# A change to a kernel

A Trainium2 kernel in raw Bass. Each change is traced through the code before it is run; then its result is given, and at the end why.

## The inputs

From the reference program:

~~~python
D_MODEL = 1024
BATCH = 1
SEQ = 256
DEPTH = 2
CHUNK = 64
Q_BLOCK = 128
LN_EPS = 1e-5
DEEPNORM_ALPHA = (2 * DEPTH) ** 0.25
DEEPNORM_BETA = (8 * DEPTH) ** -0.25
D_FF = 2816
FFN_RES = 0.5
H_A = 8
HD_A = 64
ROT_A = HD_A // 4
ROPE_THETA = 500000.0
A_W = H_A * 2 * HD_A
H_B = 16
P_B = 64
D_INNER = H_B * P_B
G_B = 2
N_B = 128
CONV_B = 4
CONV_DIM = D_INNER + 2 * G_B * N_B
H_C = 16
HD_C = 64
C_W = H_C * HD_C
N_BRANCH = 3
BR_W = 1024
_SEGMENTS = (A_W, A_W, A_W, D_INNER, CONV_DIM, H_B, C_W, C_W, C_W, N_BRANCH * D_MODEL)
SPLIT_POINTS = tuple(int(v) for v in np.cumsum(_SEGMENTS)[:-1])
N_IN = int(sum(_SEGMENTS))
DEPTH_2 = 1
D_MIX = D_MODEL
HEAD_DIM = 64
GDN_HEADS = (D_MIX // 2) // HEAD_DIM
GDN_WIDTH = GDN_HEADS * HEAD_DIM
CONV_K = 4
SWA_Q_HEADS = (D_MIX // 2) // HEAD_DIM
SWA_KV_HEADS = 2
SWA_GROUP = SWA_Q_HEADS // SWA_KV_HEADS
SWA_Q_WIDTH = SWA_Q_HEADS * HEAD_DIM
SWA_KV_WIDTH = SWA_KV_HEADS * HEAD_DIM
WINDOW = 128
BLOCK = 128
N_GROUPS = 4
def setup_inputs(seed=0):
    out = dict(first_inputs(seed))
    for name, value in second_inputs(seed + 1).items():
        if name != "x":
            out[name + "_2"] = value
    return out
def setup_inputs(seed=0):
    import zlib
    import numpy as np
    out = dict(_drawn_inputs(seed))
    spreads = {}
    factors = {'gate_bias': 8.0,
     'diff_lambda': 3.077,
     'diff_subln_g': 8.0,
     'ssm_conv_b': 7.289,
     'ssm_D': 8.0,
     'ssm_norm_g': 8.0,
     'b_ada_2': 4.749,
     'gdn_out_norm_2': 3.968,
     'q_norm_2': 8.0,
     'k_norm_2': 8.0,
     'sinks_2': 64.0,
     'b_group_2': 24.557,
     'b_router_2': 27.769}
    for name, (base, spread) in spreads.items():
        noise = np.random.default_rng([zlib.crc32(name.encode()), seed]).standard_normal(out[name].shape)
        drawn = base * np.exp(spread * noise) if base else spread * noise
        out[name] = jnp.asarray(drawn.astype(out[name].dtype))
    for name, factor in factors.items():
        out[name] = (out[name] * factor).astype(out[name].dtype)
    return out
~~~

## The kernel

This version passes the check below. Parts that the changes do not touch are left out, as marked.

~~~python
from contextlib import ExitStack
import numpy as np
import concourse.bass as bass
from concourse import mybir
F32 = mybir.dt.float32
F32R = mybir.dt.float32r
I32 = mybir.dt.int32
ACT = mybir.ActivationFunctionType
ALU = mybir.AluOpType
AX = mybir.AxisListType
P = 128
TT = 2
TOK = P * TT
D = 1024
KT = D // P
# ... lines 16 to 24 left out
HA, HDA, ROT_A = 8, 64, 16
HB, PB, GB, NB, CONV = 16, 64, 2, 128, 4
CONV_DIM = HB * PB + 2 * GB * NB
CT = CONV_DIM // P
HC, HDC = 16, 64
# ... lines 30 to 33 left out
H2, HD2, KV2 = 8, 64, 2
G2W = H2 * HD2
# ... lines 36 to 38 left out
LEVELS = 7
# ... lines 40 to 55 left out
CONSTS = {}
def shape_constants():
    p = np.arange(P)[:, None]
    j = np.arange(P)[None, :]
    parts = [
        ("ident", p == j),
        ("ones", np.ones((P, P))),
        ("upto", p <= j),
        ("from_", p >= j),
        ("chunk_add", np.where(j // 64 <= p // 64, 0, NEG)),
        ("stick_add", np.concatenate([np.where(p < j, 0, NEG), 0 * (p + j), np.where(p < j, 0, NEG)], 1)),
        ("causal_add", np.where(j <= p, 0, NEG)),
        ("window_add", np.where(j > p, 0, NEG)),
# ... lines 69 to 74 stand in the diff
    for name, f in (("cos_a", np.cos), ("sin_a", np.sin)):
        t = f(ang.astype(np.float32)).astype(np.float32).reshape(TT, P, half)
        parts.append((name, t.transpose(1, 0, 2).reshape(P, TT * half)))
    h2 = HD2 // 2
    inv2 = np.power(np.float32(10000.0), -np.arange(h2, dtype=np.float32) / np.float32(h2))
    parts.append(("inv_freq", np.broadcast_to(inv2.astype(np.float32), (P, h2))))
    li = [0.8 - 0.6 * np.exp(-0.3 * l) for l in range(LAYERS)]
    parts.append(("lam_init", np.broadcast_to(np.array(li, np.float32), (P, LAYERS))))
    parts.append(("one_minus_lam", np.broadcast_to(1.0 - np.array(li), (P, LAYERS))))
    parts.append(("minus_half", np.full((P, 64), -0.5)))
    at, cols = 0, []
    for name, a in parts:
        a = np.asarray(a, np.float32)
        CONSTS[name] = (at, a.shape[1])
# ... lines 89 to 91 left out
SHAPE_CONSTANTS = shape_constants()
def build(nc, A, out, stop=99):
# ... lines 94 to 100 left out
    def sem(name):
        return ctx.enter_context(nc.semaphore(name))
    consts = sb("consts", [P, SHAPE_CONSTANTS.shape[1]])
# ... lines 104 to 114 left out
    merged = sb("merged", [P, TT, D])
    m1 = sb("m1", [P, 6144])
    work = sb("work", [P, 16384])
    vecs = sb("vecs", [P, 1536])
    ps = ctx.enter_context(nc.psum_tensor("ps", [P, 8, 512], F32))
    def const(name, rows=P):
        at, n = CONSTS[name]
        return consts[0:rows, at:at + n]
    ident = const("ident")
    def view(t, at, *dims):
        n = int(np.prod(dims))
        names = " ".join(f"d{i}" for i in range(len(dims)))
        return t[:, at:at + n].rearrange(f"p ({names}) -> p {names}", **{f"d{i}": d for i, d in enumerate(dims)})
    m2, m3, m4 = work[:, 0:6144], work[:, 6144:8192], work[:, 8192:11264]
    br = view(work, 11264, TT, D)
    scratch = work[:, 13312:15360]
# ... lines 131 to 134 left out
    xT_work = over("xT_work", [P, KT * TOK], "xT_hi", dt=F32)
    def bc(ap, shape):
        return ap.to_broadcast(shape) if not isinstance(shape, int) else ap.to_broadcast([shape])
# ... lines 138 to 154 left out
    class Block:
# ... lines 156 to 164 left out
        def split(self, q):
# ... lines 166 to 193 left out
    def carry(eng):
        eng.sem_inc(carried, 1)
    def leave(eng, phase):
        eng.drain()
        eng.sem_inc(phase_left, 1)
        eng.wait_ge(phase_left, phase * 4 + 4)
        carry(eng)
    def load_halves(sp, b, lo, hi, dst):
        sp.wait_ge(wide_split, b.may_load)
        sp.dma_start(dst[0], lo).then_inc(wide_full[b.slot], 16)
        sp.dma_start(dst[1], hi).then_inc(wide_full[b.slot], 16)
# ... lines 205 to 210 left out
    def round_block(act, b, n=512):
        act.wait_ge(wide_full[b.slot], b.landed)
        act.wait_ge(blk, b.may_split)
        for q in range(4):
            nc.scalar.copy(b.hi[:, 2 * q:2 * q + 2, 0:n], b.tile[:, 2 * q:2 * q + 2, 0:n]).then_inc(wide_rounded, 1)
    def rest_of_block(dve, b, n=512):
        for q in range(4):
            k = slice(2 * q, 2 * q + 2)
            dve.wait_ge(wide_rounded, b.rounded(q))
            nc.vector.tensor_tensor(b.lo[:, k, 0:n], b.tile[:, k, 0:n], b.hi[:, k, 0:n], ALU.subtract).then_inc(wide_split, 1)
# ... lines 221 to 224 left out
    def products(pe, bank, stat, t, b, n=512, start=True):
        for k in range(KT):
            if t == 0 and k % 2 == 0:
                pe.wait_ge(wide_split, b.split(k // 2))
# ... lines 229 to 231 left out
    class ToFeatures:
# ... lines 233 to 242 left out
        def act(self, act, l):
            for kp in range(4):
                act.wait_ge(feat_turned, turn(l, self.nth, kp))
                nc.scalar.copy(self.dst[0][:, 2 * kp:2 * kp + 2, :], view_bank(kp, 2, TOK)).then_inc(feat_rounded, 1)
# ... lines 247 to 251 left out
    def view_bank(b, *dims):
        names = " ".join(f"d{i}" for i in range(len(dims)))
        n = int(np.prod(dims))
        return ps[:, b, 0:n].rearrange(f"p ({names}) -> p {names}", **{f"d{i}": d for i, d in enumerate(dims)})
# ... lines 256 to 261 left out
    class Gated:
# ... lines 263 to 275 left out
        def pe(self, pe, l):
# ... lines 277 to 291 left out
            def down_products(i, c):
                b, d, n = self.blocks(l, i, c)
                pe.wait_ge(down_split, d.split)
                for t in range(TT):
                    pe.wait_ge(hidT_done, n + t + 3)
                    for half in range(2):
                        cols = slice(half * 512, (half + 1) * 512)
# ... lines 299 to 311 left out
        def act(self, act, l):
            def split(i, c):
# ... lines 314 to 330 left out
        def dve(self, dve, l):
            def split(i, c):
# ... lines 333 to 356 left out
    class Norm:
# ... lines 358 to 363 left out
        def dve(self, dve, l):
            st, mv = view(small, 0, TT, 2, 6), view(small, 24, TT, 2)
# ... lines 366 to 399 left out
    class Project:
# ... lines 401 to 422 left out
        def copy(self, eng, op, l, part, c):
            kind, w, col, n, dst = self.blocks[c]
            eng.wait_ge(blk, Block(l, 0, self.q + c).done(part))
            bank = 2 * (c % 2) + part
            src = ps[:, bank:bank + 1, 0:n] if kind == "tok" else view_bank(bank, 2, TOK)
            op(dst(part), src).then_inc(copied[part], 1)
# ... lines 429 to 444 left out
    class DiffAttention:
# ... lines 446 to 451 left out
        w_turned, wT_done = sem("a_w_turned"), sem("a_wT")
        out_done, out_copied = sem("a_out"), sem("a_out_copied")
# ... lines 454 to 456 left out
        qT, kT = ([view(scratch, 1024 * e + 512 * j, 2, TOK)[0:HDA] for e in range(2)] for j in range(2))
        sm = [m2[:, 768 * e:768 * e + 768] for e in range(2)]
        w = [m2[:, 1536 + 384 * e:1920 + 384 * e] for e in range(2)]
        wT = [view(m2, 2304 + 384 * e, 3, P) for e in range(2)]
        st = m2[:, 3072:3136]
# ... lines 462 to 483 left out
        def pe(self, pe, l):
            with pe.Fori(0, HA // 2) as i:
# ... lines 486 to 510 left out
                for e in range(2):
# ... lines 512 to 514 left out
                    wT, v = self.wT[e], self.v[e]
# ... lines 516 to 543 left out
        def dve(self, dve, l):
            V, st = nc.vector, self.st
# ... lines 546 to 605 left out
            heads = br[:].rearrange("p t (h e) -> p (t h) e", e=P)
# ... lines 607 to 620 left out
    class Merge:
# ... lines 622 to 658 left out
        def dve(self, dve, l):
# ... lines 660 to 662 left out
            for c in range(2):
                cols = slice(c * 512, (c + 1) * 512)
                for t in range(TT):
                    dve.wait_ge(blk, blocks[2 * c].done(t))
                    dve.wait_ge(gate_done, l * 12 + (self.nth * 4 + 2 * c + t + 1))
                    dst = merged[:, t, cols] if self.nth == 0 else self.gates[:, t, :]
# ... lines 669 to 678 left out
    class StickBreaking:
# ... lines 680 to 682 left out
        out_done, ready = sem("c_out"), sem("c_ready")
# ... lines 684 to 697 left out
        def pe(self, pe, l):
            with pe.Fori(0, HC // 4) as i:
# ... lines 700 to 715 left out
                for g in range(2):
                    pe.wait_ge(self.v_staged, n + (g + 1))
                    pe.wait_ge(self.weighed, n + (g + 1))
                    for e in range(2):
                        cols = slice(e * HDC, (e + 1) * HDC)
# ... lines 721 to 770 left out
    def convolve(dve, dst, src, weight, bias=None):
# ... lines 772 to 783 left out
    class Scan:
# ... lines 785 to 787 left out
        cum, turned, xs_done, cb = sem("b_cum"), sem("b_turned"), sem("b_xs"), sem("b_cb")
        table_done, staged, spread, seg = sem("b_table"), sem("b_staged"), sem("b_spread"), sem("b_seg")
        exped, weighed, out_done, copied = sem("b_exped"), sem("b_weighed"), sem("b_out"), sem("b_copied")
        ready = sem("b_ready")
        QUADS = HB // 4
# ... lines 793 to 796 left out
        conv = view(m2, 0, CT, TOK)
# ... lines 798 to 801 left out
        tab = view(small, 64, 5, HB)
        st = small[:, 144:208]
        s_tab = view(vecs, 1200, 5, 4)
# ... lines 805 to 828 left out
        def pe(self, pe, l):
# ... lines 830 to 849 left out
            with pe.Fori(0, self.QUADS) as i:
# ... lines 851 to 857 left out
                for h in range(4):
                    cols = slice(h * PB, (h + 1) * PB)
# ... lines 860 to 892 left out
        def dve(self, dve, l):
# ... lines 894 to 920 left out
                V.tensor_tensor(o3[:, 0:3:2, :], c3[:, 0:3:2, :], bc(const("upto").unsqueeze(1), [P, 2, P]), ALU.mult)
# ... lines 922 to 924 left out
            with dve.Fori(0, self.QUADS) as i:
                n = l * self.QUADS + i
                dve.wait_ge(self.spread, n + 1)
                for h in range(4):
                    cols = slice(h * P, (h + 1) * P)
# ... lines 930 to 948 left out
            V.tensor_scalar(self.st[:, 4:8], self.st[:, 0:4], float(GB) / D, LN_EPS, ALU.mult, ALU.add).then_inc(pow_asked, 1)
# ... lines 950 to 953 left out
            V.tensor_tensor(br[:], br[:], bc(self.norm_g.unsqueeze(1), [P, TT, D]), ALU.mult).then_inc(self.ready, 1)
# ... lines 955 to 991 left out
    diff, stick, scan = DiffAttention(), StickBreaking(), Scan()
# ... lines 993 to 1016 left out
    def load_second(pool):
# ... lines 1018 to 1022 left out
        for dst, name in ((a_log2, "a_log_2"), (dt_bias2, "dt_bias_2"), (out_norm2, "gdn_out_norm_2"), (q_norm2, "q_norm_2"),
                          (k_norm2, "k_norm_2"), (sinks2, "sinks_2"), (router_b[:, 0:GROUPS], "b_group_2"), (router_b[:, GROUPS:], "b_router_2")):
            pool.dma_start(dst, A[name].partition_broadcast(P)).then_inc(cols_par, 16)
        for dst, name in ((router_w[:, :, 0:GROUPS], "w_group_2"), (router_w[:, :, GROUPS:], "w_router_2")):
            pool.dma_start(dst, A[name].rearrange("z (k p) n -> p (z k) n", p=P)).then_inc(cols_par, 16)
        for t in range(TT):
            pool.dma_start(pos_i[:, t:t + 1], A["positions_2"][:, t * P:(t + 1) * P].rearrange("b p -> p b")).then_inc(cols_par, 16)
        for g in range(2):
            at = (2 + 3 * g) * D
            pool.dma_start(gates2[:, g, :], A["b_ada_2"][:, at:at + D].partition_broadcast(P)).then_inc(cols_par, 16)
    COLS_PAR = 16 * 14
    class Modulation:
# ... lines 1035 to 1040 left out
        def pe(self, pe, l):
            pe.wait_ge(rows_par, 64)
            carry(pe)
            pe.transpose(ps[:, 7, 0:72], rows2, ident[0:72, 0:72]).then_inc(self.turned, 1)
            pe.wait_ge(self.c_done, 2)
            carry(pe)
            with pe.Fori(0, 2) as i:
                for c in range(6):
                    b = Block(L2, i * 3, Q_ADA + c)
                    pe.wait_ge(self.used, i * 6 + (c + 1))
                    for k in range(KT):
                        if k % 2 == 0:
                            pe.wait_ge(wide_split, b.split(k // 2))
# ... lines 1054 to 1056 left out
        def act(self, act, l):
# ... lines 1058 to 1061 left out
            act.sem_inc(self.c_done, 1)
# ... lines 1063 to 1065 left out
        def dve(self, dve, l):
# ... lines 1067 to 1070 left out
            V.tensor_tensor(c_parts[1][:], cols2[:, 0:KT], c_parts[0][:], ALU.subtract).then_inc(self.c_done, 1)
            dve.wait_ge(cols_par, COLS_PAR)
            carry(dve)
            def use(i, c):
                dve.wait_ge(blk, Block(L2, i * 3, Q_ADA + c).done(1))
                if c < 4:
                    V.tensor_tensor(self.diag[:, c % 2], view_bank(c % 2, 4, P), bc(ident.unsqueeze(1), [P, 4, P]), ALU.mult).then_inc(self.used, 1)
# ... lines 1078 to 1094 left out
    class Modulate:
# ... lines 1096 to 1105 left out
        def dve(self, dve, l):
# ... lines 1107 to 1113 left out
            V.tensor_scalar(small[:, 2:4], small[:, 0:2], 1.0 / D, RMS_EPS, ALU.mult, ALU.add).then_inc(pow_asked, 1)
# ... lines 1115 to 1124 left out
        def pool(self, pool, l):
            pool.wait_ge(pow_asked, power(L2, self.power))
            nc.gpsimd.tensor_tensor(small[:, 4:6], small[:, 2:4], const("minus_half")[:, 0:2], ALU.pow).then_inc(pow_done, 1)
# ... lines 1128 to 1144 left out
    ab_2 = view(m1, 2048 + CT * (TOK + CONV - 1), TT, 2 * H2)
    kv_s = view(m1, 5200, TT, 2 * KV2 * HD2)
    w_2 = lambda l: A["w_in_2"].rearrange("z k n -> (z k) n")
    proj_2 = Project(Q_P2, 0, [("feat", w_2, W2["qkv"] + c * 512, 512, lambda part, c=c: xbc[:, c * 4 + part * 2:c * 4 + part * 2 + 2, CONV - 1:])
                               for c in range(3)]
                     + [("tok", w_2, W2["z"], 512, lambda part: z_2[:, part:part + 1, :]),
                        ("tok", w_2, W2["ab"], 2 * H2, lambda part: ab_2[:, part:part + 1, :]),
                        ("tok", w_2, W2["sq"], 512, lambda part: q_s[:, part:part + 1, :]),
                        ("tok", w_2, W2["skv"], 256, lambda part: kv_s[:, part:part + 1, :])])
# ... lines 1154 to 1183 stand in the diff
        anu = small[:, 192:200]
        def load(self, pool, l):
            pool.dma_start(self.raw, A["conv_w_2"].rearrange("z j (c p) -> (z j c) p", p=P)).then_inc(self.par, 16)
            nc.gpsimd.memset(xbc[:, :, 0:CONV - 1], 0.0)
# ... lines 1188 to 1200 stand in the diff
            n_par = CT * CONV
            pe.wait_ge(self.par, 16)
            pe.transpose(ps[:, 7, 0:n_par], self.raw, ident[0:n_par, 0:n_par]).then_inc(self.cw_turned, 1)
            pe.wait_ge(self.decay, 1)
            g2 = self.tab[:, 0].rearrange("p t h -> p (t h)")
            pe.matmul(ps[:, 6, 0:16], const("upto"), g2, start=True, stop=True)
            pe.matmul(ps[:, 6, 16:32], const("ones"), g2, start=True, stop=True).then_inc(self.cum, 1)
            pe.wait_ge(self.silu_done, 1)
            for t in range(TT):
# ... lines 1210 to 1268 stand in the diff
            nc.scalar.copy(cw2, ps[:, 7, 0:CT * CONV]).then_inc(self.cw_done, 1)
            act.wait_ge(self.ab_abs, 1)
            nc.scalar.activation(self.sp_, self.sp_, ACT.Exp, scale=-1.0)
            nc.scalar.activation(self.anu, a_log2, ACT.Exp)
            act.drain()
            nc.scalar.activation(self.sp_, self.sp_, ACT.Ln, bias=1.0).then_inc(self.ab_log, 1)
            act.wait_ge(self.convolved, 1)
            nc.scalar.activation(self.tab[:, 2], ab_2[:, :, H2:2 * H2], ACT.Sigmoid)
            nc.scalar.activation(z_2, z_2, ACT.Silu)
            nc.scalar.activation(self.conv, self.conv, ACT.Silu)
            act.drain()
            act.sem_inc(self.silu_done, 1)
            for t in range(TT):
                act.wait_ge(self.turned, t + 1)
                ins = nc.scalar.copy(self.tok[:, t, :], ps[:, 3 * t:3 * t + 3, :].rearrange("p a b -> p (a b)"))
            ins.then_inc(self.tok_done, 1)
# ... lines 1285 to 1305 stand in the diff
            V = nc.vector
            dve.wait_ge(cols_par, COLS_PAR)
            a = view(small, 200, TT, H2)
            V.tensor_tensor(a, ab_2[:, :, 0:H2], bc(dt_bias2.unsqueeze(1), [P, TT, H2]), ALU.add)
            dve.drain()
            V.scalar_tensor_tensor(out=self.sp_, in0=a, scalar=-1.0, in1=a, op0=ALU.mult, op1=ALU.max).then_inc(self.ab_abs, 1)
            dve.wait_ge(self.ab_log, 1)
            V.scalar_tensor_tensor(out=a, in0=a, scalar=0.0, in1=self.sp_, op0=ALU.max, op1=ALU.add)
            dve.drain()
            V.scalar_tensor_tensor(out=self.tab[:, 0], in0=a, scalar=-1.0, in1=bc(self.anu.unsqueeze(1), [P, TT, H2]), op0=ALU.mult, op1=ALU.mult).then_inc(self.decay, 1)
            dve.wait_ge(self.cw_done, 1)
            convolve(dve, self.conv, xbc, lambda j, c: cw2[:, bass.ds(c + j * CT, 1)])
            dve.sem_inc(self.convolved, 1)
            dve.wait_ge(self.cum, 1)
# ... lines 1320 to 1324 left out
            dve.sem_inc(self.cums, 1)
# ... lines 1326 to 1334 left out
            dve.wait_ge(self.exps, 1)
            V.tensor_tensor(self.tab[:, 4], self.tab[:, 2], self.tab[:, 3], ALU.mult)
            dve.wait_ge(pow_done, power(L2, 1))
            r2 = self.rs_.rearrange("p (t h) -> p t h", t=TT)
            V.tensor_scalar(r2[:, :, 0:H2], r2[:, :, 0:H2], HD2 ** -0.5, None, ALU.mult)
            dve.drain()
            for t in range(TT):
# ... lines 1342 to 1393 stand in the diff
            V.tensor_tensor(sq, o, o, ALU.mult)
            dve.drain()
            V.tensor_reduce(self.ss[:, 0:16], sq.rearrange("p t (h d) -> p (t h) d", d=HD2), AX.X, ALU.add)
            dve.drain()
            V.tensor_scalar(self.ss[:, 0:16], self.ss[:, 0:16], 1.0 / HD2, RMS_EPS, ALU.mult, ALU.add).then_inc(pow_asked, 1)
            dve.wait_ge(pow_done, power(L2, 2))
            for t in range(TT):
                oh = o[:, t, :].rearrange("p (h d) -> p h d", d=HD2)
                V.tensor_tensor(oh, oh, bc(self.rs_[:, t * H2:(t + 1) * H2].unsqueeze(2), [P, H2, HD2]), ALU.mult)
# ... lines 1403 to 1408 left out
    class WindowAttention:
        roped, angles, trig_done = sem("s_roped"), sem("s_angles"), sem("s_trig")
        staged, turned, qT_done, scored, masked, exped = (sem(f"s_{n}") for n in ("staged", "turned", "qT", "scored", "masked", "exped"))
        weighed, w_turned, wT_done, out_done, ready = (sem(f"s_{n}") for n in ("weighed", "w_turned", "wT", "out", "ready"))
# ... lines 1413 to 1416 left out
        GQ = H2 // KV2
        q, k, v = view(m4, 0, TT, 256), view(m4, 512, TT, HD2), view(m4, 640, TT, HD2)
        qT, kT = view(m4, 768, GQ, TOK)[0:HD2], m4[0:HD2, 1792:1792 + TOK]
        s0, s1 = view(m2, 1280, GQ, P), view(m2, 1792, GQ, TOK)
        wT = view(m2, 2816, 3 * GQ, P)
# ... lines 1422 to 1427 left out
        def pool(self, pool, l):
            pool.wait_ge(pow_asked, power(L2, 3))
            nc.gpsimd.tensor_tensor(self.rs_, self.ss, const("minus_half")[:, 0:20], ALU.pow).then_inc(pow_done, 1)
            pool.wait_ge(self.roped, 1)
            with pool.Fori(0, KV2) as g:
                pool.wait_ge(self.out_done, g + 1)
# ... lines 1434 to 1437 left out
                nc.gpsimd.tensor_copy(self.v, kv_s[:, :, bass.ds(g * HD2 + KV2 * HD2, HD2)]).then_inc(self.staged, 1)
        def pe(self, pe, l):
            with pe.Fori(0, KV2) as g:
                pe.wait_ge(self.staged, g + 1)
# ... lines 1442 to 1460 left out
                pe.wait_ge(self.wT_done, g + 1)
# ... lines 1462 to 1466 left out
                ins.then_inc(self.out_done, 1)
            pe.wait_ge(self.ready, 1)
            self.toT.pe(pe, L2)
        def act(self, act, l):
            act.wait_ge(self.angles, 1)
            nc.scalar.activation(trig, self.ang, ACT.Sin).then_inc(self.trig_done, 1)
            with act.Fori(0, KV2) as g:
                act.wait_ge(self.turned, g + 1)
                nc.scalar.mul(self.qT, ps[0:HD2, 0:2, :].rearrange("p a (h n) -> p (a h) n", n=TOK), HD2 ** -0.5).then_inc(self.qT_done, 1)
# ... lines 1476 to 1479 left out
                nc.scalar.activation(self.esink, self.esink, ACT.Exp).then_inc(self.exped, 1)
                act.wait_ge(self.w_turned, g + 1)
                nc.scalar.copy(self.wT, ps[:, 0:3, :].rearrange("p a (h n) -> p (a h) n", n=P)).then_inc(self.wT_done, 1)
                act.wait_ge(self.out_done, g + 2)
                nc.scalar.copy(br[:, :, bass.ds(g * 256 + G2W, 256)], view_bank(6, TT, 256))
            act.drain()
            act.sem_inc(self.ready, 1)
            self.toT.act(act, L2)
        def dve(self, dve, l):
# ... lines 1489 to 1505 left out
            flat = lambda ap: ap.rearrange("p a t n -> p (a t n)")
# ... lines 1507 to 1513 left out
            V.tensor_scalar(flat(self.ang), flat(self.ang), 3.1415925, -3.1415925, ALU.min, ALU.max).then_inc(self.angles, 1)
            heads = lambda ap: ap.rearrange("p t (h d) -> p t h d", d=HD2)
# ... lines 1516 to 1545 left out
            dve.sem_inc(self.roped, 1)
            causal, window = (bc(const(n).unsqueeze(1), [P, self.GQ, P]) for n in ("causal_add", "window_add"))
            with dve.Fori(0, KV2) as g:
                dve.wait_ge(self.turned, g + 1)
                V.tensor_copy(self.kT, ps[0:HD2, 2, 0:TOK]).then_inc(self.qT_done, 1)
# ... lines 1551 to 1566 left out
                dve.sem_inc(self.masked, 1)
# ... lines 1568 to 1576 left out
    class Router:
# ... lines 1578 to 1593 left out
        def act(self, act, l):
            act.wait_ge(self.maxed, 1)
            nc.scalar.activation(self.sub, self.sub, ACT.Exp).then_inc(self.exped, 1)
            act.wait_ge(self.diffed, 1)
            nc.scalar.activation(self.e2, self.e2, ACT.Exp).then_inc(self.exped2, 1)
# ... lines 1599 to 1607 left out
        def dve(self, dve, l):
# ... lines 1609 to 1615 left out
            V.tensor_tensor(self.sub, gl, bc(self.gm.unsqueeze(2), [P, TT, GROUPS]), ALU.subtract).then_inc(self.maxed, 1)
# ... lines 1617 to 1631 left out
            V.tensor_tensor(self.e2, self.m2_, self.m1_, ALU.subtract).then_inc(self.diffed, 1)
# ... lines 1633 to 1657 left out
    modulation, delta, window, router = Modulation(), DeltaRule(), WindowAttention(), Router()
# ... lines 1659 to 1670 left out
    def _(sp):
        sp.dma_start(consts[:], A["shape_constants"]).then_inc(in_par, 16)
# ... lines 1673 to 1676 left out
        for phase in (modulation, proj_2, out_2, experts):
            phase.sp(sp, L2)
        sp.wait_ge(phase_left, (LAYERS * PHASES + len(SECOND) + 1) * 4)
        sp.dma_start(out.rearrange("b (t p) d -> p (b t) d", p=P), x[:]).then_inc(stored, 16)
        sp.wait_ge(stored, 16)
    @block.tensor
    def _(pe):
# ... lines 1684 to 1690 stand in the diff
        pe.sem_inc(diff.turned, 3)
        pe.wait_ge(in_par, 32)
        pe.wait_ge(zeroed, 1)
        turn_x.pe(pe, 0)
        leave(pe, 0)
        with pe.Fori(0, LAYERS) as l:
            for n, phase in enumerate(LAYER):
                phase.pe(pe, l)
# ... lines 1699 to 1704 left out
    def _(act):
        act.sem_inc(copied[0], 2)
# ... lines 1707 to 1717 left out
    def _(dve):
        dve.sem_inc(hid_done, 2)
        dve.sem_inc(hidT_done, 2)
        dve.sem_inc(wide_split, WS0)
        dve.sem_inc(down_split, DS0)
        dve.sem_inc(copied[1], 2)
        dve.sem_inc(diff.out_copied, 2)
        dve.sem_inc(modulation.used, 2)
# ... lines 1726 to 1781 left out
~~~

## The check

Each version is built for the chip and then run in the instruction-level simulator with its race detector on. The run must end, and the outputs must be finite and agree with the reference within bounds. A version can fail by a data race, a semaphore race, a deadlock, NaN or inf, wrong values, a read of memory that it has not written, or a refusal by the build. The simulator fills memory that was never written with NaN and refuses most reads of bytes that still belong to an earlier tile.

## Change 1, to the kernel above

~~~diff
--- before.py
+++ after.py
@@ -69,6 +69,7 @@
     ]
     for b in [1 << n for n in range(LEVELS)]:
         parts.append((f"level{b}", ((j // b) % 2 == 1) & (p // b == j // b - 1)))
+    parts.append(("level_end", np.zeros((P, P))))
     half = ROT_A // 2
     inv = np.float32(500000.0) ** (-np.arange(half, dtype=np.float32) * np.float32(2.0) / np.float32(ROT_A))
     ang = np.arange(TOK, dtype=np.float32)[:, None] * inv[None, :].astype(np.float32)
@@ -1154,30 +1155,31 @@
     class DeltaRule:
         par, cw_turned, cw_done, convolved, silu_done = sem("g_par"), sem("g_cw_turned"), sem("g_cw"), sem("g_conv"), sem("g_silu")
         turned, tok_done = sem("g_turned"), sem("g_tok")
-        ab_abs, ab_log, decay, cum, cums, exps, table = (sem(f"g_{n}") for n in ("ab_abs", "ab_log", "decay", "cum", "cums", "exps", "table"))
-        staged, scaled, split, splitT = sem("g_staged"), sem("g_scaled"), sem("g_split"), sem("g_splitT")
+        ab_abs, ab_log, decay, cum, cums, exps = (sem(f"g_{n}") for n in ("ab_abs", "ab_log", "decay", "cum", "cums", "exps"))
+        scaled, split, splitT = sem("g_scaled"), sem("g_split"), sem("g_splitT")
         gram, seg, dec, mats = sem("g_gram"), sem("g_seg"), sem("g_dec"), sem("g_mats")
-        level, lt, lt_done, upd, upd_done = sem("g_level"), sem("g_lt"), sem("g_lt_done"), sem("g_upd"), sem("g_upd_done")
-        u0, u0_done, state, state_done = sem("g_u0"), sem("g_u0_done"), sem("g_state"), sem("g_state_done")
+        level, lt, upd = sem("g_level"), sem("g_lt"), sem("g_upd")
+        lt0_done, lt1_done = sem("g_lt0_done"), sem("g_lt1_done")
+        u0, u0_done, wT_done, state, state_done = (sem(f"g_{n}") for n in ("u0", "u0_done", "wT_done", "state", "state_done"))
         vnew, vnew_done, out_done = sem("g_vnew"), sem("g_vnew_done"), sem("g_out")
         copied = sem("g_copied")
-        QUADS = H2 // 4
         raw = m1[0:CT * CONV, 5800:5800 + P]
-        conv = view(m2, 0, CT, TOK)
-        tok = view(m2, 3072, TT, 3 * G2W)
-        stage = view(m3, 0, 3, TT, 256)
-        kb, vb, kg, qg, kd = (view(m1, 2048 + 512 * i, TT, 256) for i in range(5))
-        kT, kbT, qT = (view(m2, 1024 * i, 8, P)[0:HD2] for i in range(3))
-        qgT = view(m3, 1536, 4, P)[0:HD2]
-        e, mT, aT = (view(m4, 1024 * i, 8, P) for i in range(3))
-        T, Tt = (merged[:, i, :].rearrange("p (s n) -> p s n", s=8) for i in range(2))
-        LT, LmT = view(xT_work, 0, 8, P), view(xT_work, 1024, 8, P)
-        brf = scratch
-        vn = view(brf, 0, 8, HD2)
-        wT = view(brf, 512, 4, P)[0:HD2]
-        st, stn = view(brf, 1024, 4, HD2)[0:HD2], view(brf, 1280, 4, HD2)[0:HD2]
+        conv = view(work, 0, CT, TOK)
+        tok = view(work, 3072, TT, 3 * G2W)
+        q_, k_, v_ = tok[:, :, 0:G2W], tok[:, :, G2W:2 * G2W], tok[:, :, 2 * G2W:]
+        vb, kd, kg = (view(m1, 2048 + 1024 * n, TT, G2W) for n in range(3))
+        kb, qg = (view(work, 1024 * n, TT, G2W) for n in range(2))
+        kT, kbT, qT = ([view(work, 6144 + 3072 * e + 1024 * n, 8, P)[0:HD2] for e in range(2)] for n in range(3))
+        e, mT, aT = ([view(work, 2048 * n + 1024 * e, 8, P) for e in range(2)] for n in range(3))
+        LT = e
+        LmT = [view(work, 6144 + 1024 * e, 8, P) for e in range(2)]
+        T = [merged[:, e, :].rearrange("p (s n) -> p s n", n=P) for e in range(2)]
+        Tt = [view(xT_work, D * e, 8, P) for e in range(2)]
+        st, stn = ([view(work, 8192 + 512 * e + 256 * n, 4, HD2)[0:HD2] for e in range(2)] for n in range(2))
+        vn = [view(scratch, 512 * e, 8, HD2) for e in range(2)]
+        wT = [view(scratch, 1024 + 512 * e, 4, P)[0:HD2] for e in range(2)]
+        qgT = [view(work, 15360 + 512 * e, 4, P)[0:HD2] for e in range(2)]
         tab = view(small, 0, 6, TT, H2)
-        s_tab = view(vecs, 900, 6, TT, 4)
         sp_ = view(small, 96, TT, H2)
         ss, rs_ = small[:, 112:144], small[:, 144:176]
         gend = view(small, 176, TT, H2)
@@ -1188,13 +1190,6 @@
         def pool(self, pool, l):
             pool.wait_ge(pow_asked, power(L2, 1))
             nc.gpsimd.tensor_tensor(self.rs_, self.ss, const("minus_half")[:, 0:32], ALU.pow).then_inc(pow_done, 1)
-            pool.wait_ge(self.table, 1)
-            with pool.Fori(0, self.QUADS) as i:
-                pool.wait_ge(self.out_done, i + 1)
-                for j in range(3):
-                    nc.gpsimd.tensor_copy(self.stage[:, j], self.tok[:, :, bass.ds(i * 256 + j * G2W, 256)])
-                flat = self.tab.rearrange("p f t h -> p (f t) h")
-                nc.gpsimd.tensor_copy(self.s_tab.rearrange("p f t h -> p (f t) h"), flat[:, :, bass.ds(i * 4, 4)]).then_inc(self.staged, 1)
             pool.wait_ge(pow_asked, power(L2, 2))
             nc.gpsimd.tensor_tensor(self.rs_[:, 0:16], self.ss[:, 0:16], const("minus_half")[:, 0:16], ALU.pow).then_inc(pow_done, 1)
         def pe(self, pe, l):
@@ -1210,59 +1205,72 @@
                 for c in range(CT):
                     ins = pe.transpose(ps[:, 3 * t + c // 4, (c % 4) * P:(c % 4 + 1) * P], self.conv[:, c, t * P:(t + 1) * P], ident)
                 ins.then_inc(self.turned, 1)
-            pe.wait_ge(self.table, 1)
-            with pe.Fori(0, self.QUADS) as i:
-                pe.wait_ge(self.scaled, i + 1)
-                carry(pe)
-                for n, src in enumerate((self.stage[:, 1], self.kb, self.stage[:, 0])):
-                    for s in range(8):
-                        t, h = divmod(s, 4)
-                        ins = pe.transpose(ps[0:HD2, 2 * n + t, h * P:(h + 1) * P], src[:, t, h * HD2:(h + 1) * HD2], ident)
+            head = lambda ap, t, e, h: ap[:, t, (4 * e + h) * HD2:(4 * e + h + 1) * HD2]
+            heads = [(t, h) for t in range(TT) for h in range(4)]
+            for e in range(2):
+                pe.wait_ge(self.scaled, 1)
+                if e:
+                    pe.wait_ge(self.splitT, 2)
+                for n, src in enumerate((self.k_, self.kb, self.q_)):
+                    for t, h in heads:
+                        pe.transpose(ps[0:HD2, 2 * n + t, h * P:(h + 1) * P], head(src, t, e, h), ident)
                 for h in range(4):
-                    ins = pe.transpose(ps[0:HD2, 6, h * P:(h + 1) * P], self.qg[:, 1, h * HD2:(h + 1) * HD2], ident)
+                    ins = pe.transpose(ps[0:HD2, 6, h * P:(h + 1) * P], head(self.qg, 1, e, h), ident)
                 ins.then_inc(self.split, 1)
-                pe.wait_ge(self.splitT, i * 2 + 2)
-                for s in range(8):
-                    t, h = divmod(s, 4)
-                    cols = slice(h * P, (h + 1) * P)
-                    pe.matmul(ps[:, t, cols], self.s_tab[:, 0, t, h:h + 1].to_broadcast([P, P]), const("upto"), start=True, stop=True)
-                    pe.matmul(ps[:, 2 + t, cols], self.kT[:, s, :], self.kbT[:, s, :], start=True, stop=True)
-                    ins = pe.matmul(ps[:, 4 + t, cols], self.kT[:, s, :], self.qT[:, s, :], start=True, stop=True)
+            for e in range(2):
+                pe.wait_ge(self.splitT, 4)
+                if e:
+                    pe.wait_ge(self.mats, 1)
+                for t, h in heads:
+                    s, cols = 4 * t + h, slice(h * P, (h + 1) * P)
+                    pe.matmul(ps[:, t, cols], self.tab[:, 0, t, 4 * e + h:4 * e + h + 1].to_broadcast([P, P]), const("upto"), start=True, stop=True)
+                    pe.matmul(ps[:, 2 + t, cols], self.kT[e][:, s, :], self.kbT[e][:, s, :], start=True, stop=True)
+                    ins = pe.matmul(ps[:, 4 + t, cols], self.kT[e][:, s, :], self.qT[e][:, s, :], start=True, stop=True)
                 ins.then_inc(self.gram, 1)
-                for v in range(LEVELS):
-                    n = i * LEVELS + v
-                    pe.wait_ge(self.level, n + 1)
-                    for s in range(8):
-                        ins = pe.matmul(ps[:, s // 4, (s % 4) * P:(s % 4 + 1) * P], self.LmT[:, s, :], self.T[:, s, :], start=True, stop=True)
+            pe.wait_ge(self.mats, 2)
+            carry(pe)
+            with pe.Fori(0, LEVELS) as v:
+                for e in range(2):
+                    pe.wait_ge(self.level, v * 2 + (e + 1))
+                    for t, h in heads:
+                        s = 4 * t + h
+                        ins = pe.matmul(ps[:, 4 * e + t, h * P:(h + 1) * P], self.LmT[e][:, s, :], self.T[e][:, s, :], start=True, stop=True)
                     ins.then_inc(self.lt, 1)
-                    pe.wait_ge(self.lt_done, n * 2 + 2)
-                    for s in range(8):
-                        cols = slice((s % 4) * P, (s % 4 + 1) * P)
-                        pe.matmul(ps[:, 2 + s // 4, cols], self.Tt[:, s, :], self.LT[:, s, :], start=True, stop=True)
-                        ins = pe.matmul(ps[:, 4 + s // 4, cols], self.LT[:, s, :], self.Tt[:, s, :], start=True, stop=True)
+                for e in range(2):
+                    pe.wait_ge(self.lt0_done, v * 2 + (e + 1))
+                    pe.wait_ge(self.lt1_done, v * 2 + (e + 1))
+                    for t, h in heads:
+                        s, cols = 4 * t + h, slice(h * P, (h + 1) * P)
+                        pe.matmul(ps[:, 4 * e + 2 + t, cols], self.Tt[e][:, s, :], self.LT[e][:, s, :], start=True, stop=True)
+                        ins = pe.matmul(ps[:, 4 * e + t, cols], self.LT[e][:, s, :], self.Tt[e][:, s, :], start=True, stop=True)
                     ins.then_inc(self.upd, 1)
-                pe.wait_ge(self.upd_done, i + 1)
+            cols = lambda h: slice(h * HD2, (h + 1) * HD2)
+            for e in range(2):
+                pe.wait_ge(self.level, LEVELS * 2 + e + 1)
                 for h in range(4):
-                    pe.matmul(ps[:, 6, h * HD2:(h + 1) * HD2], self.Tt[:, h, :], self.vb[:, 0, h * HD2:(h + 1) * HD2], start=True, stop=True)
+                    pe.matmul(ps[:, 4 * e, cols(h)], self.Tt[e][:, h, :], head(self.vb, 0, e, h), start=True, stop=True)
+                    ins = pe.matmul(ps[0:HD2, 4 * e + 1, h * P:(h + 1) * P], head(self.kg, 1, e, h), self.Tt[e][:, 4 + h, :], start=True, stop=True)
+                ins.then_inc(self.u0, 1)
+            for e in range(2):
+                pe.wait_ge(self.u0_done, e + 1)
                 for h in range(4):
-                    ins = pe.matmul(ps[0:HD2, 0, h * P:(h + 1) * P], self.kg[:, 1, h * HD2:(h + 1) * HD2], self.Tt[:, 4 + h, :], start=True, stop=True)
-                ins.then_inc(self.u0, 1)
-                pe.wait_ge(self.u0_done, i * 2 + 2)
+                    ins = pe.matmul(ps[0:HD2, 4 * e + 2, cols(h)], head(self.kd, 0, e, h), self.vn[e][:, h, :], start=True, stop=True)
+                ins.then_inc(self.state, 1)
+            for e in range(2):
+                pe.wait_ge(self.wT_done, e + 1)
+                pe.wait_ge(self.state_done, e + 1)
                 for h in range(4):
-                    ins = pe.matmul(ps[0:HD2, 1, h * HD2:(h + 1) * HD2], self.kd[:, 0, h * HD2:(h + 1) * HD2], self.vn[:, h, :], start=True, stop=True)
-                ins.then_inc(self.state, 1)
-                pe.wait_ge(self.state_done, i + 1)
+                    o = ps[:, 4 * e + 3, cols(h)]
+                    pe.matmul(o, self.Tt[e][:, 4 + h, :], head(self.vb, 1, e, h), start=True, stop=False)
+                    ins = pe.matmul(o, self.wT[e][:, h, :], self.stn[e][:, h, :], start=False, stop=True)
+                ins.then_inc(self.vnew, 1)
+            for e in range(2):
+                pe.wait_ge(self.vnew_done, e + 1)
                 for h in range(4):
-                    o = ps[:, 2, h * HD2:(h + 1) * HD2]
-                    pe.matmul(o, self.Tt[:, 4 + h, :], self.vb[:, 1, h * HD2:(h + 1) * HD2], start=True, stop=False)
-                    ins = pe.matmul(o, self.wT[:, h, :], self.stn[:, h, :], start=False, stop=True)
-                ins.then_inc(self.vnew, 1)
-                pe.wait_ge(self.vnew_done, i + 1)
-                for h in range(4):
-                    pe.matmul(ps[:, 7, h * HD2:(h + 1) * HD2], self.aT[:, h, :], self.vn[:, h, :], start=True, stop=True)
-                    o = ps[:, 7, 256 + h * HD2:256 + (h + 1) * HD2]
-                    pe.matmul(o, self.qgT[:, h, :], self.st[:, h, :], start=True, stop=False)
-                    ins = pe.matmul(o, self.aT[:, 4 + h, :], self.vn[:, 4 + h, :], start=False, stop=True)
+                    pe.matmul(ps[:, 4 * e, cols(h)], self.aT[e][:, h, :], self.vn[e][:, h, :], start=True, stop=True)
+                    o = ps[:, 4 * e, cols(4 + h)]
+                    pe.matmul(o, self.qgT[e][:, h, :], self.st[e][:, h, :], start=True, stop=False)
+                    ins = pe.matmul(o, self.aT[e][:, 4 + h, :], self.vn[e][:, 4 + h, :], start=False, stop=True)
                 ins.then_inc(self.out_done, 1)
         def act(self, act, l):
             act.wait_ge(self.cw_turned, 1)
@@ -1285,21 +1293,23 @@
             act.wait_ge(self.cums, 1)
             nc.scalar.activation(self.tab[:, 3], self.tab[:, 1], ACT.Exp)
             nc.scalar.activation(self.tab[:, 5], self.gend, ACT.Exp).then_inc(self.exps, 1)
-            with act.Fori(0, self.QUADS) as i:
-                act.wait_ge(self.split, i + 1)
-                two = lambda b: ps[0:HD2, b:b + 2, :].rearrange("p a (h n) -> p (a h) n", n=P)
-                nc.scalar.copy(self.kT, two(0))
-                nc.scalar.copy(self.qgT, ps[0:HD2, 6, :].rearrange("p (h n) -> p h n", n=P)).then_inc(self.splitT, 1)
-                act.wait_ge(self.seg, i + 1)
-                nc.scalar.activation(self.e, self.e, ACT.Exp).then_inc(self.dec, 1)
-                for v in range(LEVELS):
-                    n = i * LEVELS + v
-                    act.wait_ge(self.lt, n + 1)
-                    nc.scalar.copy(self.LT[:, 0:4, :], view_bank(0, 4, P)).then_inc(self.lt_done, 1)
-                act.wait_ge(self.u0, i + 1)
-                nc.scalar.copy(self.wT, ps[0:HD2, 0, :].rearrange("p (h n) -> p h n", n=P)).then_inc(self.u0_done, 1)
-                act.wait_ge(self.out_done, i + 2)
-                nc.scalar.copy(br[:, :, bass.ds(i * 256, 256)], view_bank(7, TT, 256))
+            for e in range(2):
+                act.wait_ge(self.split, e + 1)
+                nc.scalar.copy(self.kT[e], ps[0:HD2, 0:2, :].rearrange("p a (h n) -> p (a h) n", n=P))
+                nc.scalar.copy(self.qgT[e], view_bank(6, 4, P)[0:HD2]).then_inc(self.splitT, 1)
+            for e in range(2):
+                act.wait_ge(self.seg, e + 1)
+                nc.scalar.activation(self.e[e], self.e[e], ACT.Exp).then_inc(self.dec, 1)
+            with act.Fori(0, LEVELS) as v:
+                for e in range(2):
+                    act.wait_ge(self.lt, v * 2 + (e + 1))
+                    nc.scalar.copy(self.LT[e][:, 0:4, :], view_bank(4 * e, 4, P)).then_inc(self.lt0_done, 1)
+            for e in range(2):
+                act.wait_ge(self.u0, e + 1)
+                nc.scalar.copy(self.wT[e], view_bank(4 * e + 1, 4, P)[0:HD2]).then_inc(self.wT_done, 1)
+            for e in range(2):
+                act.wait_ge(self.out_done, e + 1)
+                nc.scalar.copy(br[:, :, 256 * e:256 * (e + 1)], view_bank(4 * e, TT, 256))
             act.drain()
             act.sem_inc(self.copied, 1)
         def dve(self, dve, l):
@@ -1342,52 +1352,57 @@
                 qk = self.tok[:, t, 0:1024].rearrange("p (h d) -> p h d", d=HD2)
                 V.tensor_tensor(qk, qk, bc(r2[:, t, :].unsqueeze(2), [P, 16, HD2]), ALU.mult)
             dve.drain()
-            dve.sem_inc(self.table, 1)
-            lev = consts[:, CONSTS["level1"][0]:CONSTS["level1"][0] + LEVELS * P].rearrange("p (v n) -> p v n", n=P)
-            with dve.Fori(0, self.QUADS) as i:
-                dve.wait_ge(self.staged, i + 1)
-                heads = lambda ap: ap.rearrange("p t (h d) -> p (t h) d", d=HD2)
-                f = lambda n: bc(self.s_tab[:, n].rearrange("p t h -> p (t h)").unsqueeze(2), [P, 8, HD2])
-                V.tensor_tensor(heads(self.kb), heads(self.stage[:, 1]), f(2), ALU.mult)
-                V.tensor_tensor(heads(self.vb), heads(self.stage[:, 2]), f(2), ALU.mult)
-                V.tensor_tensor(heads(self.kg), heads(self.stage[:, 1]), f(4), ALU.mult)
-                V.tensor_tensor(heads(self.qg), heads(self.stage[:, 0]), f(3), ALU.mult)
-                V.tensor_tensor(heads(self.kd), heads(self.stage[:, 1]), f(5), ALU.mult).then_inc(self.scaled, 1)
-                V.tensor_copy(self.T, bc(ident.unsqueeze(1), [P, 8, P]))
-                V.tensor_copy(self.Tt, bc(ident.unsqueeze(1), [P, 8, P]))
-                dve.wait_ge(self.split, i + 1)
-                two = lambda b: ps[0:HD2, b:b + 2, :].rearrange("p a (h n) -> p (a h) n", n=P)
-                V.tensor_copy(self.kbT, two(2))
-                V.tensor_copy(self.qT, two(4)).then_inc(self.splitT, 1)
-                dve.wait_ge(self.gram, i + 1)
+            for dst, src, f in ((self.kb, self.k_, 2), (self.qg, self.q_, 3), (self.vb, self.v_, 2), (self.kg, self.k_, 4), (self.kd, self.k_, 5)):
+                for t in range(TT):
+                    heads = [ap[:, t, :].rearrange("p (h d) -> p h d", d=HD2) for ap in (dst, src)]
+                    V.tensor_tensor(heads[0], heads[1], bc(self.tab[:, f, t, :].unsqueeze(2), [P, H2, HD2]), ALU.mult)
+            dve.drain()
+            dve.sem_inc(self.scaled, 1)
+            for e in range(2):
+                V.tensor_copy(self.T[e], bc(ident.unsqueeze(1), [P, 8, P]))
+                V.tensor_copy(self.Tt[e], bc(ident.unsqueeze(1), [P, 8, P]))
+            big = lambda b: ps[:, b:b + 2, :].rearrange("p a (h n) -> p (a h) n", n=P)
+            for e in range(2):
+                dve.wait_ge(self.split, e + 1)
+                V.tensor_copy(self.kbT[e], big(2)[0:HD2])
+                V.tensor_copy(self.qT[e], big(4)[0:HD2]).then_inc(self.splitT, 1)
+            lev = consts[:, CONSTS["level1"][0]:CONSTS["level1"][0] + (LEVELS + 1) * P].rearrange("p (v n) -> p v n", n=P)
+            for e in range(2):
+                dve.wait_ge(self.gram, e + 1)
                 for s in range(8):
                     t, h = divmod(s, 4)
-                    ins = V.tensor_scalar(self.e[:, s, :], ps[:, t, h * P:(h + 1) * P], self.s_tab[:, 1, t, h:h + 1], 0.0, ALU.subtract, ALU.min)
+                    ins = V.tensor_scalar(self.e[e][:, s, :], ps[:, t, h * P:(h + 1) * P], self.tab[:, 1, t, 4 * e + h:4 * e + h + 1], 0.0, ALU.subtract, ALU.min)
                 ins.then_inc(self.seg, 1)
-                dve.wait_ge(self.dec, i + 1)
-                V.tensor_tensor(self.e, self.e, bc(const("upto").unsqueeze(1), [P, 8, P]), ALU.mult)
+                dve.wait_ge(self.dec, e + 1)
+                V.tensor_tensor(self.e[e], self.e[e], bc(const("upto").unsqueeze(1), [P, 8, P]), ALU.mult)
                 dve.drain()
-                big = lambda b: ps[:, b:b + 2, :].rearrange("p a (h n) -> p (a h) n", n=P)
-                V.tensor_tensor(self.mT, self.e, big(2), ALU.mult)
-                V.tensor_tensor(self.aT, self.e, big(4), ALU.mult)
-                dve.drain()
-                for v in range(LEVELS):
-                    n = i * LEVELS + v
-                    V.tensor_tensor(self.LmT, self.mT, bc(lev[:, v:v + 1, :], [P, 8, P]), ALU.mult).then_inc(self.level, 1)
-                    dve.wait_ge(self.lt, n + 1)
-                    V.tensor_copy(self.LT[:, 4:8, :], view_bank(1, 4, P)).then_inc(self.lt_done, 1)
-                    dve.wait_ge(self.upd, n + 1)
-                    V.tensor_tensor(self.T, self.T, big(2), ALU.subtract)
-                    V.tensor_tensor(self.Tt, self.Tt, big(4), ALU.subtract)
+                V.tensor_tensor(self.mT[e], self.e[e], big(2), ALU.mult)
+                V.tensor_tensor(self.aT[e], self.e[e], big(4), ALU.mult).then_inc(self.mats, 1)
+            dve.drain()
+            for e in range(2):
+                V.tensor_tensor(self.LmT[e], self.mT[e], bc(lev[:, 0:1, :], [P, 8, P]), ALU.mult).then_inc(self.level, 1)
+            with dve.Fori(0, LEVELS) as v:
+                for e in range(2):
+                    dve.wait_ge(self.lt, v * 2 + (e + 1))
+                    V.tensor_copy(self.LT[e][:, 4:8, :], view_bank(4 * e + 1, 4, P)).then_inc(self.lt1_done, 1)
+                for e in range(2):
+                    dve.wait_ge(self.upd, v * 2 + (e + 1))
+                    V.tensor_tensor(self.T[e], self.T[e], big(4 * e + 2), ALU.subtract)
+                    V.tensor_tensor(self.Tt[e], self.Tt[e], big(4 * e), ALU.subtract)
+                    V.tensor_tensor(self.LmT[e], self.mT[e], bc(lev[:, bass.ds(v + 1, 1), :], [P, 8, P]), ALU.mult)
                     dve.drain()
-                dve.sem_inc(self.upd_done, 1)
-                dve.wait_ge(self.u0, i + 1)
-                V.tensor_copy(self.vn[:, 0:4, :], ps[:, 6, 0:256].rearrange("p (h n) -> p h n", n=HD2)).then_inc(self.u0_done, 1)
-                dve.wait_ge(self.state, i + 1)
-                V.tensor_copy(self.st, ps[0:HD2, 1, 0:256].rearrange("p (h n) -> p h n", n=HD2))
-                V.tensor_scalar(self.stn, ps[0:HD2, 1, 0:256].rearrange("p (h n) -> p h n", n=HD2), -1.0, None, ALU.mult).then_inc(self.state_done, 1)
-                dve.wait_ge(self.vnew, i + 1)
-                V.tensor_copy(self.vn[:, 4:8, :], ps[:, 2, 0:256].rearrange("p (h n) -> p h n", n=HD2)).then_inc(self.vnew_done, 1)
+                    dve.sem_inc(self.level, 1)
+            for e in range(2):
+                dve.wait_ge(self.u0, e + 1)
+                V.tensor_copy(self.vn[e][:, 0:4, :], ps[:, 4 * e, 0:256].rearrange("p (h n) -> p h n", n=HD2)).then_inc(self.u0_done, 1)
+            for e in range(2):
+                dve.wait_ge(self.state, e + 1)
+                s = ps[0:HD2, 4 * e + 2, 0:256].rearrange("p (h n) -> p h n", n=HD2)
+                V.tensor_copy(self.st[e], s)
+                V.tensor_scalar(self.stn[e], s, -1.0, None, ALU.mult).then_inc(self.state_done, 1)
+            for e in range(2):
+                dve.wait_ge(self.vnew, e + 1)
+                V.tensor_copy(self.vn[e][:, 4:8, :], ps[:, 4 * e + 3, 0:256].rearrange("p (h n) -> p h n", n=HD2)).then_inc(self.vnew_done, 1)
             dve.wait_ge(self.copied, 1)
             o = br[:, :, 0:G2W]
             sq = view(m3, 0, TT, G2W)
@@ -1684,7 +1699,7 @@
         pe.sem_inc(blk, BLK0)
         pe.sem_inc(dn, DN0)
         pe.sem_inc(hid_turned, 2)
-        for s in (scan, delta, window):
+        for s in (scan, window):
             pe.sem_inc(s.out_done, 1)
         for s in (diff.out_done, stick.out_done, stick.scored):
             pe.sem_inc(s, 2)
~~~

### Trace

1. The hunks, in order.
 - Constants: a zero block `level_end` [128,128] is appended directly after `level64`.
 - `DeltaRule` declarations: `table`, `staged`, `lt_done` and `upd_done` go; `lt0_done`, `lt1_done` and `wT_done` come. Per-half lists, and full-width views for `kb`, `qg`, `vb`, `kd`, `kg`, replace the quad buffers over `work`, `m1`, `merged`, `xT_work` and `scratch`; `s_tab` goes.
 - Pool: the staging loop goes.
 - PE: two unrolled halves e=0,1 replace the quad loop, with a `Fori` over 7 levels; from the level loop on, banks become 4e..4e+3.
 - ACT: the same split, with `lt0_done` and `wT_done`.
 - DVE: scaling straight from `tok` and `tab`, two halves, and `LmT` prepared one level ahead.
 - Start: `delta.out_done` is no longer pre-incremented.

2. Constants. `lev` spans `(LEVELS + 1) * P` = 1024 columns from `level1`. Seven level blocks and `level_end` fill them exactly. `bass.ds(v + 1, 1)` runs 1 to 7, so the last trip reads the zero block and stays in bounds. The growth is 512 bytes per partition; the total cannot be formed from the printed lines.

3. Column map of `work`. `conv` 0-3072, `tok` 3072-6144, `kb` 0-1024, `qg` 1024-2048. For e=0, `kT` 6144, `kbT` 7168, `qT` 8192; for e=1, 9216, 10240, 11264-12288. `e` 0-2048, `mT` 2048-4096, `aT` 4096-6144, `LmT` 6144-8192, `st`/`stn` 8192-9216, `qgT` 15360-16384, ending exactly at the buffer's width. In `scratch`, `vn` takes 0-1024 and `wT` 1024-2048. In `m1`, `vb`, `kd`, `kg` take 2048-5120, below `ab_2` at 2048+12*259 = 5156. Other users of `work` 15360-16384 are in lines left out. The class-body comprehensions use only enclosing or global names, and their `e` is local, so they do not take the list named `e`.

4. Does `kb` destroy `conv` too early? PE transposes `conv`, ACT copies into `tok` and raises `tok_done`. DVE's wait for it is in left-out lines, but the printed in-place scaling of `tok` already depended on that. The drain after that scaling covers the new same-engine reads. `vb`, `kd`, `kg` cover `xbc`, whose last printed reader is `convolve` on DVE, before `convolved` and `cum`.

5. Who writes the factors? `f` is 2 (`Sigmoid`, ACT before `silu_done`), 3 and 5 (ACT before `exps`), 4 (DVE, then a drain). DVE has waited for `exps`. PE reads `tab[:, 0]`, written before `decay`, which PE waited for. `tab[:, 1]` supplies the segment scalar on DVE as the copied table did. With the Pool loop gone nobody waits for `table` or `staged`; Pool goes from `power(L2, 1)` to `power(L2, 2)`, both asked by DVE, and the loop's `out_done` wait disappears with its pre-increment. ACT now waits for 1 and 2, which PE supplies after a start of 0.

6. Transposes. e=0 waits `scaled` 1, then fills banks 0-5 and 6. ACT reads 0-1 and 6, DVE 2-3 and 4-5; each adds one to `splitT`. Can `splitT` reach 2 from one engine twice? ACT's second increment needs `split` 2, which PE gives only after `splitT` 2. So 2 means both. All four increments are needed for 4. The overwrites of `kb`, `qg` and `tok` by `e`, `mT`, `aT` come after `gram` 1, which follows `splitT` 4 and hence both halves' transposes.

7. Gram. e=0 writes banks 0-5; e=1 waits `mats` 1. DVE's `mats` sits on the `aT[0]` product, after the segment reads of banks 0-1 and the `mT[0]` read of 2-3, and ScalarE/VectorE queues are strict FIFO by the Trainium skill's PSUM page. `seg` and `dec` go 1, 2 in step with `e + 1`. In-place multiplication by `upto` is drained before `mT` and `aT`. `LmT[0]` covers `kT[0]` and `kbT[0]`, and is written only after `gram` 2; a drain precedes its reading of `mT`.

8. Level counts. Before the loop `level` reaches 2; each trip adds 2. At v=0 PE waits 1 and 2, at v=3 it waits 7 and 8, at v=6 13 and 14; after the loop 15 and 16, the final total being 2+14=16. `lt`, `lt0_done`, `lt1_done` and `upd` each reach `v * 2 + (e + 1)` from one engine only. PE issues lt(0), lt(1), upd(0), upd(1); DVE consumes in that order, so no cycle appears.

9. Level data. For half e, lt fills banks 4e and 4e+1; ACT reads the first and DVE the second, and upd overwrites them only after both done counts. Could ACT or DVE share a bank with PE during half 1? Half 0 owns 0-3 and half 1 owns 4-7, so no. upd puts `Tt`ᵀ·`LT` in 4e+2, 4e+3 and `LT`ᵀ·`Tt` in 4e, 4e+1; DVE subtracts `big(4 * e + 2)` from `T` and `big(4 * e)` from `Tt`, the old arithmetic with renamed banks. `LmT` for v+1 is written after upd(v), hence after lt(v) read it; the drain then precedes `dve.sem_inc(self.level, 1)`.

10. `LT = e`. ACT first writes it after lt at v=0, which is behind `mats` 2, so DVE's reads of the decay are over. DVE writes slots 4-7 and ACT 0-3; PE reads all eight only after both. `T` and `Tt` are filled with the identity before that final drain ahead of the loop. `Tt` in `xT_work` could meet an older PE read of the features; DVE is already past `cum`, a later instruction on PE's stream, and matmuls complete in program order.

11. Tail. u0 uses banks 4e (`vb`) and 4e+1 (`wT`, [64,128] per head). DVE copies `vn` 0-3 from 4e while ACT copies 4e+1: different banks. state writes 4e+2 after `u0_done`. vnew waits `wT_done` and `state_done`, then writes 4e+3. The output returns to 4e, after `u0_done` released it. Accumulation pairs are issued start then finish, one head at a time, so a later start clears bits only of finished groups; the PSUM page says it clears bits, not data. `stn` stays negated, and `st` replaces `qT[0]`, whose gram reads are done.

12. Output. ACT copies bank 4e as [2,256] into `br` columns 256e, matching heads 4e to 4e+3. `br` begins at 11264, over `qT[1]`, which gram e=1 finished reading long before. DVE waits `copied`, raised after a drain, before its `sq` over `LmT[0]`.

13. PE's `carry` after `scaled` is gone and one stands after `mats` 2. Its role is only printed as an increment of `carried`; nothing printed ties a data dependence to it, since every handoff above has its own semaphore.

14. Weighing. No certain fault was found. The riskiest new access is the one-level-ahead write of `LmT[e]` beside PE's level matmuls; it closes with `dve.wait_ge(self.upd, v * 2 + (e + 1))` and the drain before `level`. The remaining doubt is a hidden live range in `work` 15360-16384 or a left-out use of a removed name. The forecast is a pass.

Verdict before the run: it passes the check (chance of passing: 84 in 100).

### Result

The version passed the check.

## Why change 1 passed

A near version failed with a semaphore race:

~~~text
SemaphoreRace: DVE (I-11253) increments semaphore 206:g_lt_done from 2 to 3 and is not ordered after PE (I-5657)'s wait for it >= 2, which can be met by Activation (I-7992) (incremented it to 2) and also by this update: on hardware the wait may pass after either.
~~~

From that version to this one:

~~~diff
--- before.py
+++ after.py
@@ -1159,6 +1159,7 @@
         scaled, split, splitT = sem("g_scaled"), sem("g_split"), sem("g_splitT")
         gram, seg, dec, mats = sem("g_gram"), sem("g_seg"), sem("g_dec"), sem("g_mats")
-        level, lt, lt_done, upd = sem("g_level"), sem("g_lt"), sem("g_lt_done"), sem("g_upd")
-        u0, u0_done, state, state_done = sem("g_u0"), sem("g_u0_done"), sem("g_state"), sem("g_state_done")
+        level, lt, upd = sem("g_level"), sem("g_lt"), sem("g_upd")
+        lt0_done, lt1_done = sem("g_lt0_done"), sem("g_lt1_done")
+        u0, u0_done, wT_done, state, state_done = (sem(f"g_{n}") for n in ("u0", "u0_done", "wT_done", "state", "state_done"))
         vnew, vnew_done, out_done = sem("g_vnew"), sem("g_vnew_done"), sem("g_out")
         copied = sem("g_copied")
@@ -1237,5 +1238,6 @@
                     ins.then_inc(self.lt, 1)
                 for e in range(2):
-                    pe.wait_ge(self.lt_done, v * 4 + (2 * e + 2))
+                    pe.wait_ge(self.lt0_done, v * 2 + (e + 1))
+                    pe.wait_ge(self.lt1_done, v * 2 + (e + 1))
                     for t, h in heads:
                         s, cols = 4 * t + h, slice(h * P, (h + 1) * P)
@@ -1251,9 +1253,10 @@
                 ins.then_inc(self.u0, 1)
             for e in range(2):
-                pe.wait_ge(self.u0_done, 2 * e + 2)
+                pe.wait_ge(self.u0_done, e + 1)
                 for h in range(4):
                     ins = pe.matmul(ps[0:HD2, 4 * e + 2, cols(h)], head(self.kd, 0, e, h), self.vn[e][:, h, :], start=True, stop=True)
                 ins.then_inc(self.state, 1)
             for e in range(2):
+                pe.wait_ge(self.wT_done, e + 1)
                 pe.wait_ge(self.state_done, e + 1)
                 for h in range(4):
@@ -1301,8 +1304,8 @@
                 for e in range(2):
                     act.wait_ge(self.lt, v * 2 + (e + 1))
-                    nc.scalar.copy(self.LT[e][:, 0:4, :], view_bank(4 * e, 4, P)).then_inc(self.lt_done, 1)
+                    nc.scalar.copy(self.LT[e][:, 0:4, :], view_bank(4 * e, 4, P)).then_inc(self.lt0_done, 1)
             for e in range(2):
                 act.wait_ge(self.u0, e + 1)
-                nc.scalar.copy(self.wT[e], view_bank(4 * e + 1, 4, P)[0:HD2]).then_inc(self.u0_done, 1)
+                nc.scalar.copy(self.wT[e], view_bank(4 * e + 1, 4, P)[0:HD2]).then_inc(self.wT_done, 1)
             for e in range(2):
                 act.wait_ge(self.out_done, e + 1)
@@ -1382,5 +1385,5 @@
                 for e in range(2):
                     dve.wait_ge(self.lt, v * 2 + (e + 1))
-                    V.tensor_copy(self.LT[e][:, 4:8, :], view_bank(4 * e + 1, 4, P)).then_inc(self.lt_done, 1)
+                    V.tensor_copy(self.LT[e][:, 4:8, :], view_bank(4 * e + 1, 4, P)).then_inc(self.lt1_done, 1)
                 for e in range(2):
                     dve.wait_ge(self.upd, v * 2 + (e + 1))
~~~

The easiest place to break is the level loop. PE issues `lt` for both halves before it waits for either copy, so ACT and DVE can each run one half ahead.

The near version counted both engines on `g_lt_done`, and PE waited for `v * 4 + (2 * e + 2)`. At v=0, e=0 that is 2. ACT's copies for e=0 and e=1 alone reach 2, while DVE may not have written `LT[0][:, 4:8, :]`. The message says: Activation (I-7992) incremented it to 2, and DVE (I-11253) then moved it from 2 to 3, unordered with PE's wait (I-5657). The message shows the race: different increments can meet the wait, and the one it did not count, DVE's, is ordered neither after the wait nor after the increments that it counted.

Here `lt0_done` belongs to ACT and `lt1_done` to DVE. PE waits for `v * 2 + (e + 1)` on each, so neither engine can stand in for the other. The old `u0_done` wait for `2 * e + 2` had the same shape (likely the same fault, not run alone). It is now `u0_done` from DVE and `wT_done` from ACT.

`splitT` is still shared, but it is safe. PE gives `split` 2 only after `pe.wait_ge(self.splitT, 2)`, so the first two increments come from two engines, and the later wait needs all four.

On a chip. No chip run of this version is shown, and a pass in the simulator leaves that open.

The trace in hindsight. Step 8 decided it: `lt0_done` and `lt1_done` each have one incrementing engine. Step 6 closed the one count still shared, `splitT`. Step 14 named the `LmT` write as riskiest, and its closing lines hold, but the near run broke at the copy counts.

Step 7 is false in "`LmT[0]` covers `kT[0]` and `kbT[0]`". `LmT[0]` is columns 6144-7168, which is `kT[0]` only; `kbT[0]` at 7168-8192 lies under `LmT[1]`. Both are written after `gram` 2, so the conclusion stands.

Step 4 rested on a left-out DVE wait, and step 3 left other users of `work` 15360-16384 open. The pass settles these two for the simulator only; it also settles step 14's doubt about a removed name.

To carry over. When a loop is split into halves that the producer issues together, check every semaphore that two engines increment: if one engine can supply the awaited count by itself, the wait does not prove the other's copy.
